# A change to a kernel

A Trainium2 kernel in raw Bass. Each change is traced through the code before it is run; then its result is given, and at the end why.

## The inputs

From the reference program:

~~~python
D_MODEL = 1024
BATCH = 1
SEQ = 1024
DEPTH = 1
N_MEM = 256
EPS = 1e-6
POOL_WINDOWS = (2, 4, 8, 16)
N_POOL_GROUPS = len(POOL_WINDOWS)
POOL_WIDTH = D_MODEL // 2
POOL_GC = POOL_WIDTH // N_POOL_GROUPS
FOX_HEADS = 8
FOX_DH = 64
FOX_WIDTH = FOX_HEADS * FOX_DH
Q_BLOCK = 128
GATE_WIDTH = 2 * D_MODEL
IN_SPLITS = (POOL_WIDTH, POOL_WIDTH + FOX_WIDTH, POOL_WIDTH + 2 * FOX_WIDTH,
             POOL_WIDTH + 3 * FOX_WIDTH, POOL_WIDTH + 3 * FOX_WIDTH + FOX_HEADS)
IN_COLS = POOL_WIDTH + 3 * FOX_WIDTH + FOX_HEADS + GATE_WIDTH
X_HEADS = 4
X_DH = 128
X_WIDTH = X_HEADS * X_DH
D_FF = ((8 * D_MODEL // 3 + 255) // 256) * 256
kernel_name = "hybrid_pool_fox_gated_block"
_drawn_inputs = setup_inputs
def setup_inputs(seed: int = 0) -> dict:
    key = jax.random.key(seed)
    ks = jax.random.split(key, 24)
    f32 = jnp.float32
    def nrm(k, shape, fan_in):
        return jax.random.normal(k, shape, f32) * (fan_in ** -0.5)
    def gain(k, shape):
        return 1.0 + 0.05 * jax.random.normal(k, shape, f32)
    L = DEPTH
    return {
        "x": jax.random.normal(ks[0], (BATCH, SEQ, D_MODEL), f32),
        "mem": jax.random.normal(ks[1], (BATCH, N_MEM, D_MODEL), f32),
        "norm_mix_g": gain(ks[2], (L, D_MODEL)),
        "w_in": nrm(ks[3], (L, D_MODEL, IN_COLS), D_MODEL),
        "b_forget": 3.0 + 0.5 * jax.random.normal(ks[4], (L, FOX_HEADS), f32),
        "b_gate": 0.02 * jax.random.normal(ks[5], (L, GATE_WIDTH), f32),
        "pool_w": nrm(ks[6], (L, N_POOL_GROUPS, POOL_GC, POOL_GC), POOL_GC),
        "pool_scale": gain(ks[7], (L, POOL_WIDTH)),
        "w_pool_out": nrm(ks[8], (L, POOL_WIDTH, D_MODEL), POOL_WIDTH),
        "w_fox_out": nrm(ks[9], (L, FOX_WIDTH, D_MODEL), FOX_WIDTH),
        "w_out": nrm(ks[10], (L, D_MODEL, D_MODEL), D_MODEL),
        "norm_x_g": gain(ks[11], (L, D_MODEL)),
        "norm_mem_g": gain(ks[12], (L, D_MODEL)),
        "w_xq": nrm(ks[13], (L, D_MODEL, X_WIDTH), D_MODEL),
        "w_xkv": nrm(ks[14], (L, D_MODEL, 2 * X_WIDTH), D_MODEL),
        "w_xo": nrm(ks[15], (L, X_WIDTH, D_MODEL), X_WIDTH),
        "norm_ffn_g": gain(ks[16], (L, D_MODEL)),
        "w_ffn_in": nrm(ks[17], (L, D_MODEL, 2 * D_FF), D_MODEL),
        "w_ffn_out": nrm(ks[18], (L, D_FF, D_MODEL), D_FF),
        "norm_final_g": gain(ks[19], (D_MODEL,)),
    }
def setup_inputs(seed=0):
    import zlib
    import numpy as np
    out = dict(_drawn_inputs(seed))
    spreads = {}
    factors = {'b_gate': 8.0, 'norm_x_g': 8.0, 'norm_mem_g': 7.502, 'norm_ffn_g': 8.0}
    for name, (base, spread) in spreads.items():
        noise = np.random.default_rng([zlib.crc32(name.encode()), seed]).standard_normal(out[name].shape)
        drawn = base * np.exp(spread * noise) if base else spread * noise
        out[name] = __import__('jax').numpy.asarray(drawn.astype(out[name].dtype))
    for name, factor in factors.items():
        out[name] = (out[name] * factor).astype(out[name].dtype)
    return out
~~~

## The kernel

This version passes the check below. Parts that the changes do not touch are left out, as marked.

~~~python
from contextlib import ExitStack
import concourse.bass as bass
from concourse import mybir
FP32 = mybir.dt.float32
F32R = mybir.dt.float32r
ALU = mybir.AluOpType
ACT = mybir.ActivationFunctionType
AX = mybir.AxisListType.X
P = 128
S = 1024
D = 1024
T = S // P
KD = D // P
HALF = 512
EPS = 1e-6
WINDOWS = (2, 4, 8, 16)
NG = len(WINDOWS)
PAD = 16
POOL_W = D // 2
HEADS, DH = 8, 64
PAIRS = HEADS // 2
# ... lines 22 to 50 left out
P1, P2, P3, P7, P5, P6, P4 = range(7)
# ... lines 52 to 77 left out
FREED = {P2: "C11", P3: "C12", P7: "U3", P5: "C22", P6: "U2", P4: "C21"}
NF = 16
PAIR_COL = ([COL_G + 2 * P * i for i in range(4)] + [COL_G + D, 0, 2 * P, COL_G + D + 2 * P, COL_G + D + 4 * P]
            + [COL_V, COL_V + 2 * P, COL_Q, COL_K, COL_Q + 2 * P, COL_K + 2 * P, COL_G + D + 6 * P])
GATE_OF = {0: 0, 1: 2, 2: 4, 3: 6, 4: 8, 7: 10, 8: 12, 15: 14}
U_PAIRS, V_PAIRS, QK0, QK_REST = (5, 6), (9, 10), (11, 12), (13, 14)
LAST_PAIR = NF - 1
STEADY = (P1, P2, P3, P6, P5, P7, P4)
# ... lines 86 to 92 stand in the diff
NTH1 = {gq: n for n, gq in enumerate(ORDER1)}
N_STAGE, N_FRONT = len(STAGE), len(ORDER1)
RING1 = 6
LEAD1 = 4
QUADS = ("C11", "C12", "C21", "C22")
# ... lines 98 to 116 stand in the diff
    copied, summed, stored, signed = {}, {}, {}, {}
    nc_, ns_, ng_ = 0, 0, 0
    for n, (g, q) in enumerate(STAGE):
        for what in {P1: ("p1",), P6: ("u2",), P7: ("u3",)}.get(q, ()):
            nc_ += 1
            copied[what, g] = nc_
        for what in summed_at(g, q):
            ns_ += 1
            summed[what, g] = ns_
            if g in GATE_OF and g != LAST_PAIR and what in QUADS:
# ... lines 127 to 135 left out
FX, FEV, FST, FSIG = front_counts()
def front_bank(g, q):
    if g < EARLY:
        return {P2: 4 + g % 2, P3: 4 + 2 * (g % 2), P5: 5 + 2 * (g % 2), P4: 4 + 2 * (g % 2)}.get(q, g)
    x, y, z, w = front_banks(g)
    return {P1: x, P6: x, P7: x, P2: y, P4: y, P3: z, P5: w}[q]
def front_banks(g):
# ... lines 143 to 149 stand in the diff
          w_fox_out, w_out, norm_x_g, norm_mem_g, w_xq, w_xkv, w_xo, norm_ffn_g, w_ffn_in,
          w_ffn_out, norm_final_g, out):
    x2, mem2, out2 = x[0], mem[0], out[0]
    w_in, w_out, w_xq, w_xkv, w_xo = w_in[0], w_out[0], w_xq[0], w_xkv[0], w_xo[0]
# ... lines 154 to 162 left out
    with ctx:
# ... lines 164 to 191 left out
        ident = keep("ident", [P, P])
        ident_r = keep("ident_r", [P, P], F32R)
        mask = keep("mask", [P, P])
        mask_r = keep("mask_r", [P, P], F32R)
        x_t = [place(f"x_t{i}", kb, [P, D]) for i, kb in enumerate((64, 68, 72, 76, 80, 84, 172, 156))]
# ... lines 197 to 215 left out
        d_hi = place("d_hi", 0, [P, NG, S], F32R)
        d_lo = place("d_lo", 16, [P, NG, S], F32R)
        qk_first = place("qk_first", 148, [P, 2, HALF])
        qk_st = place("qk_st", 32, [P, 2, HALF])
# ... lines 220 to 291 left out
        consts_set, small_in, gain_in = sem("consts_set"), sem("small_in"), sem("gain_in")
# ... lines 293 to 295 left out
        f_copied, f_ev, f_signed, def_ev = sem("f_copied"), sem("f_ev"), sem("f_signed"), sem("def_ev")
# ... lines 297 to 302 left out
        d_in, d_hi_ready, d_lo_ready, mix_done, mix_hi, mix_lo = ([sem(f"d_in{i}") for i in range(2)], sem("d_hi_ready"), sem("d_lo_ready"),
# ... lines 304 to 309 left out
        qk_hi, qk_lo, q2_zeroed, negc_loaded = sem("qk_hi"), sem("qk_lo"), sem("q2_zeroed"), [sem(f"negc_loaded{i}") for i in range(3)]
# ... lines 311 to 327 left out
        s_sum, op_hi, op_lo, prod_done = sem("s_sum"), sem("op_hi"), sem("op_lo"), sem("prod_done")
        p1_ready, ev, silu_ready, hid_ready, h_summed, hs_stored = (sem("p1_ready"), sem("ev"), sem("silu_ready"), sem("hid_ready"),
                                                                    sem("h_summed"), sem("hs_stored"))
        quad_in = {q: [sem(f"quad_in_{q}{i}") for i in range(len(GROUPS))] for q in ("B11", "B22")}
        quad_all = {q: sem(f"quad_in_{q}") for q in ("B12", "B21")}
# ... lines 333 to 363 left out
        def half_of(h):
            return slice(h * HALF, (h + 1) * HALF)
        def tile_of(t):
            return slice(t * P, (t + 1) * P)
        slot_hi = [w_hi[(C_XO + 1 + i // 2) % SLOTS][:, half_of(i % 2)] for i in range(6)] + [t[:, :] for t in late_hi]
        slot_lo = [w_lo[(C_XO + 1 + i // 2) % SLOTS][:, half_of(i % 2)] for i in range(6)] + [t[:, :] for t in late_lo]
        front_hi = [w_hi[i // 2][:, half_of(i % 2)] for i in range(RING1)]
        front_lo = [w_lo[i // 2][:, half_of(i % 2)] for i in range(RING1)]
        def front_raw(g, half):
            return raw_f[half] if g % 2 == 0 else w_raw[half][:, :].rearrange("p (k n) -> p k n", n=2 * P)
        def front_operand(g, q):
            if g in (2, 3) and q in (P1, P2):
                return e_raw[g - 2][0 if q == P1 else 1][:, :, :]
            if q in (P1, P2, P4):
                return front_raw(g, 0 if q == P1 else 1)[:, :, P:] if q == P4 else front_raw(g, 0 if q == P1 else 1)[:, :, 0:P]
            return by_k(s_sum1[:, {P7: 0, P6: 1, P3: 2, P5: 3}[q], :])
# ... lines 380 to 386 stand in the diff
        def quadrant(g, i):
            r, h = divmod(i, 2)
            if g in U_PAIRS:
                return u_sb[:, 2 * (g - U_PAIRS[0]) + r, PAD + h * HALF:PAD + (h + 1) * HALF]
            return c_first[:, g, :] if g < EARLY and i == 0 else c_st[:, i, :]
        def stored_row(g, i):
            r, h = divmod(i, 2)
            if g in GATE_OF:
                return gate_dram[GATE_OF[g] + r][:, half_of(h)]
            row = {11: -1, 12: 2, 13: 1, 14: 4}[g] + r
            return qk_dram[row][:, half_of(h)]
# ... lines 398 to 417 left out
        def _(sp):
# ... lines 419 to 439 left out
            def load_front(g):
                sp.wait_ge(op_lo, NTH1[g - 2, P4] + 1)
# ... lines 442 to 444 left out
            def store_c(g, what):
# ... lines 446 to 448 left out
                if g == LAST_PAIR and what != "C11":
                    sp.wait_ge(def_ev, {"C21": 2, "C22": 3, "C12": 4}[what])
                elif g in GATE_OF and g != LAST_PAIR:
                    sp.wait_ge(f_signed, FSIG[what, g])
                else:
                    sp.wait_ge(f_ev, FEV[what, g])
                sp.dma_start(stored_row(g, i), c_first[:, g, :] if g < EARLY and i == 0 else c_st[:, i, :]).then_inc(c_stored[i], 16)
# ... lines 456 to 458 left out
            for t in range(4):
                sp.dma_start(x_t[t][:], x2[tile_of(t), :]).then_inc(x_loaded[t], 16)
            for g in range(2):
                load_first(g, 0)
            for t in range(4, T):
                sp.dma_start(x_t[t][:], x2[tile_of(t), :]).then_inc(x_loaded[t], 16)
# ... lines 465 to 484 left out
            for g in range(EARLY, LAST_PAIR):
# ... lines 486 to 488 left out
                for what in ("C12", "C22", "C21"):
                    store_c(g, what)
                for i in {7: (0, 1), 8: (2,), 9: (3,)}.get(g, ()):
                    store_d(i)
            store_c(LAST_PAIR, "C11")
            def load_qk(p, r):
                which, h = divmod(r, 2)
                i = r % 2
                if (p, r) in ((2, 0), (2, 1)):
                    sp.wait_ge(prod_done, N_STAGE + 3)
                if p > 1 or r >= 2:
                    sp.wait_ge(qk_lo, 8 * p + 2 * r - 2 if r >= 2 else 8 * p - 4 + 2 * r + 2)
# ... lines 501 to 516 stand in the diff
                    store_c(LAST_PAIR, "C21")
                if u == 2:
                    sp.wait_ge(prod_done, N_STAGE + 2)
                    for e in range(2):
                        sp.wait_ge(d_stored[e], 32)
                    for g in range(NG):
# ... lines 523 to 536 stand in the diff
                if u == PAIRS * T:
                    sp.wait_ge(w_used, C_FO)
                    for i in range(4):
                        sp.wait_ge(c_stored[i], 16 * FST[i, LAST_PAIR])
                    for m in range(KD):
                        sp.dma_start(gf[m][:], gate_dram[KD + m]).then_inc(gf_in[m // 4], 16)
                if u in SPLIT_AT:
                    load_raw(SPLIT_AT[u] + 2)
            for n in range(SPLIT_AT[PAIRS * T] + 3, C_FF):
                load_raw(n)
            def load_pair(g):
                if g >= 2:
                    sp.wait_ge(op_lo, N_FRONT + NTH[g - 2, P4] + 1)
# ... lines 550 to 568 left out
            def load_quad(q, i):
                two_, col = {"B11": (0, 0), "B12": (0, 1), "B21": (1, 0), "B22": (1, 1)}[q]
                sp.wait_ge(prod_done, N_FRONT + N_PROD - {"B11": 5, "B22": 4, "B12": 1, "B21": 0}[q])
# ... lines 572 to 597 left out
        def _(pool):
            nc.gpsimd.memset(ident[:], 0.0).then_inc(consts_set, 1)
            nc.gpsimd.memset(mask[:], 0.0).then_inc(consts_set, 1)
            nc.gpsimd.memset(minus_half[:], -0.5).then_inc(consts_set, 1)
            pool.wait_ge(consts_set, 3)
            nc.gpsimd.affine_select(out=ident[:], in_=ident[:], compare_op=ALU.not_equal, fill=1.0, base=0,
                                    pattern=[[-1, P]], channel_multiplier=1).then_inc(consts_set, 1)
            nc.gpsimd.affine_select(out=mask[:], in_=mask[:], compare_op=ALU.is_ge, fill=MASKED, base=0,
                                    pattern=[[-1, P]], channel_multiplier=1).then_inc(consts_set, 1)
            nc.gpsimd.iota(count_i[:], pattern=[[1, PAD]], base=1, channel_multiplier=0).then_inc(consts_set, 1)
# ... lines 608 to 621 left out
            def front_sum(g, i):
# ... lines 623 to 625 left out
                if i == 0:
                    for half in range(2):
                        pool.wait_ge(pair_in[g % 2][half], 16 * (g // 2 + 2))
                    if g:
                        pool.wait_ge(op_lo, NTH1[g - 1, P7] + 1)
# ... lines 631 to 647 left out
            for t in range(4):
                pool.wait_ge(xn_ready, 4 + t + 1)
                nc.gpsimd.tensor_tensor(tok_f[:, t, :], x_t[4 + t][:, 0:HALF], x_t[t][:, 0:HALF], ALU.subtract).then_inc(t_sum, 1)
            nc.gpsimd.memset(f_w[:, :, HEADS:F_ROWS].bitcast(FP32), 0.0).then_inc(consts_set, 1)
            for i in range(4):
                front_sum(0, i)
            for t in range(4):
                pool.wait_ge(unit_done, 12 + t + 1)
                nc.gpsimd.tensor_tensor(tok_f[:, t, :], x_t[4 + t][:, HALF:], tok_f[:, t, :], ALU.subtract).then_inc(t_sum, 1)
            for i in range(4):
                front_sum(1, i)
            for t in range(4):
                pool.wait_ge(unit_done, 16 + t + 1)
                nc.gpsimd.tensor_tensor(tok_f[:, t, :], tok_f[:, t, :], x_t[t][:, HALF:], ALU.subtract).then_inc(t_sum, 1)
# ... lines 662 to 672 left out
            pool.wait_ge(op_lo, NTH1[LAST_PAIR - 1, P4] + 1)
# ... lines 674 to 709 left out
            def w_sums(g):
                for half in range(2):
                    pool.wait_ge(pair_in[g % 2][half], 8 * NF + 16 * (g // 2 + 2))
                if g:
                    pool.wait_ge(op_lo, N_FRONT + NTH[g - 1, P6] + 1)
# ... lines 715 to 766 left out
            for k in range(NJ):
                pool.wait_ge(t_split, 2 * NJ + k + 1)
                nc.gpsimd.tensor_tensor(wq["B12"][:, k, :], wq["B12"][:, k, :], wq["B11"][:, k, :], ALU.add).then_inc(quad_sum, 1)
            for k in range(NJ):
                pool.wait_ge(quad_sum, NJ + k + 1)
                pool.wait_ge(quad_all["B21"], 16 * len(GROUPS))
                nc.gpsimd.tensor_tensor(wq["B11"][:, k, :], wq["B12"][:, k, :], wq["B21"][:, k, :], ALU.subtract).then_inc(quad_sum, 1)
# ... lines 774 to 780 left out
        def _(act):
            def split_hi(n):
# ... lines 783 to 785 left out
                else:
                    act.wait_ge(prod_done, (N_STAGE + 2, N_FRONT, N_STAGE)[n])
                w = width(n)
                nc.scalar.activation(w_hi[n % SLOTS][:, 0:w], w_raw[n % RAWS][:, 0:w], ACT.Copy).then_inc(hi_ready, 1)
            def square(n, src, junk):
                if n:
                    act.wait_ge(ss_ready, n)
                nc.scalar.activation(junk, src, ACT.Square, accum_out=ss[:, n:n + 1]).then_inc(ss_ready, 1)
            def xt_hi_of(n, bank, dst):
                act.wait_ge(xt_done, n + 1)
                nc.scalar.activation(dst, two(bank).rearrange("p (k n) -> p k n", n=P), ACT.Copy).then_inc(xt_hi, 1)
# ... lines 797 to 800 left out
            def front_unit_hi(u):
                q, t, bank = front_unit(u)
                act.wait_ge(unit_done, u + 1)
                if u == 24:
                    act.wait_ge(op_lo, 2 * EARLY)
                nc.scalar.activation(h_hi[q][:, :, tile_of(t)], by_k(ps[:, bank, :]), ACT.Copy).then_inc(unit_hi, 1)
            def front_hi_of(n):
                g, q = ORDER1[n]
                if n >= RING1:
                    act.wait_ge(prod_done, n - RING1 + 1)
                if g < 2 and q in (P1, P2):
                    act.wait_ge(pair_in[g][0 if q == P1 else 1], 16)
                elif g < EARLY and q in (P1, P2):
                    act.wait_ge(raw_loaded[g - 2], 32)
                elif q in (P1, P2, P4):
                    act.wait_ge(pair_in[g % 2][0 if q == P1 else 1], 16 * (g // 2 + 2))
# ... lines 817 to 825 stand in the diff
                                             scale=DH ** -0.5).then_inc(qk_hi, 1)
                    nc.scalar.activation((k1 if which else q1)[p % 2][a][own, half_of(h)], src[own, :], ACT.Copy,
                                         scale=1.0 if which else DH ** -0.5).then_inc(qk_hi, 1)
            def quadrant_ready(g, q):
                if g == LAST_PAIR or not summed_at(g, q):
# ... lines 831 to 833 left out
                if g in GATE_OF:
                    m = GATE_OF[g] + i // 2
                    act.wait_ge(f_ev, FEV[what, g])
                    nc.scalar.activation(quadrant(g, i), quadrant(g, i), ACT.Sigmoid, bias=bg[:, m:m + 1]).then_inc(f_signed, 1)
                if g in QK0 and i < 2:
                    act.wait_ge(f_ev, FEV[what, g])
                    qk_hi_of(0, 2 * (g - QK0[0]) + i, c_st[:, i, :])
            for t in range(3):
                front_square(t)
# ... lines 843 to 854 stand in the diff
            for n, (g, q) in enumerate(STAGE):
                if q == P1:
                    act.wait_ge(prod_done, n + 1)
                    if g:
                        act.wait_ge(f_ev, FEV["C11", g - 1])
                    nc.scalar.activation(p1_t[:], ps[:, front_bank(g, q), :], ACT.Copy).then_inc(f_copied, 1)
                if q == P6:
                    act.wait_ge(prod_done, n + 1)
                    if g:
                        act.wait_ge(f_ev, FEV["C12", g - 1])
                    nc.scalar.activation((u2_last if g == LAST_PAIR else u2_t)[:], ps[:, front_bank(g, q), :],
                                         ACT.Copy).then_inc(f_copied, 1)
                if q == P7:
                    act.wait_ge(prod_done, n + 1)
                    if g:
                        act.wait_ge(f_ev, FEV["C21", g - 1])
                    nc.scalar.activation(u3_t[:], ps[:, front_bank(g, q), :], ACT.Copy).then_inc(f_copied, 1)
                if q == P1 and g - 1 in V_PAIRS:
# ... lines 873 to 875 left out
                    for i in range(4):
# ... lines 877 to 879 left out
                        nc.scalar.activation(v_sb[:, 4 * h:4 * h + 4, c0:c0 + P], by_k(ps[:, front_banks(g - 1)[i], :]),
                                             ACT.Copy).then_inc(v_copied, 1)
                for u in UNITS_AFTER.get(n, ()):
                    front_unit_hi(u)
                if n == 8:
                    act.wait_ge(f_w_step, 2)
                    nc.scalar.activation(f_w[:, :, 0:HEADS], f_raw[:], ACT.Copy).then_inc(f_w_step, 1)
# ... lines 887 to 889 left out
                    quadrant_ready(*STAGE[n - 1])
                if (g, q) == (1, P7):
                    act.wait_ge(f_moved, 1)
# ... lines 893 to 911 stand in the diff
                    for s in range(4):
                        act.wait_ge(c_stored[s], 16 * FST[s, LAST_PAIR])
                nc.scalar.activation(o_sb[:, v // T, tile_of(v % T)], ps[:, 6, 0:P], ACT.Copy).then_inc(pv_copied, 1)
            def o_hi_of(p):
                act.wait_ge(pv_copied, T * (p + 1))
                nc.scalar.activation(o_hi[p][:], o_sb[:, p, :], ACT.Copy).then_inc(o_hi_ready, 1)
            for u in range(PAIRS * T + 1):
                p, i = divmod(u, T)
                if u in SPLIT_AT:
                    split_hi(SPLIT_AT[u])
# ... lines 922 to 924 left out
                def copy_groups(part):
                    for g, (a, j0, n) in part:
                        act.wait_ge(pt_done, groups_before(u - 1) + g + 1)
                        nc.scalar.activation(prob_t[:, a, j0 * P:(j0 + n) * P], ps[:, 4 + g % 2, 0:n * P],
                                             ACT.Copy).then_inc(pt_copied, 1)
                copy_groups(groups[:2])
                if u < PAIRS * T:
                    n = (i + 1) * P
                    for a in range(2):
                        act.wait_ge(sc_biased, 2 * u + a + 1)
                        nc.scalar.activation(prob[u % 2][:, a, 0:n], prob[u % 2][:, a, 0:n], ACT.Exp,
# ... lines 936 to 945 stand in the diff
                        act.wait_ge(mix_done, m + 1)
                    else:
# ... lines 948 to 957 stand in the diff
            o_hi_of(PAIRS - 1)
            for m in (6, 7):
                act.wait_ge(gf_in[1], 64)
                nc.scalar.activation(gf[m][:], gf[m][:], ACT.Sigmoid, bias=bg[:, KD + m:KD + m + 1]).then_inc(gate_ready, 1)
            for j in range(4):
                split_hi(C_FO + 3 + j)
                for m in (2 * j, 2 * j + 1):
                    act.wait_ge(z_sum, m + 1)
                    nc.scalar.activation(z_hi[:, m, :], gf[m][:], ACT.Copy).then_inc(z_hi_ready, 1)
# ... lines 967 to 979 left out
            for s in range(10):
# ... lines 981 to 985 left out
                if s in (2, 4):
                    act.wait_ge(w_used, C_XK + s)
                    nc.scalar.activation(xk_hi[:, s - 2:s, :], ps[:, s // 2 - 1, :].rearrange("p (h m) -> p h m", m=MEM),
                                         ACT.Copy).then_inc(kv_hi, 1)
                if s == 8:
                    act.wait_ge(w_used, C_XQ)
                    for t in range(2):
                        nc.scalar.activation(xv_hi[:, t, :], ps[:, 4 + t, :], ACT.Copy).then_inc(kv_hi, 1)
                if s >= 2:
                    xt_hi_of(XT_CROSS + s - 2, cross_banks(s - 2), hx_hi[:, :, tile_of(s - 2)])
            def xpt_hi_of(h, half):
                act.wait_ge(xpt_done, 2 * h + half + 1)
                nc.scalar.activation(xpt_hi[:], ps[:, 4:6, :], ACT.Copy).then_inc(xpt_hi_ready, 1)
            def xo_hi_of(h, half):
                act.wait_ge(xpv_done, 2 * h + half + 1)
                nc.scalar.activation(xo_hi[:, h, half_of(half)], ps[:, 6 + half, :], ACT.Copy).then_inc(xo_hi_ready, 1)
            def xq_hi_of(h, half):
# ... lines 1003 to 1006 left out
                nc.scalar.activation(xq_hi[:, half_of(half)], ps[:, half, :], ACT.Copy).then_inc(xq_hi_ready, 1)
# ... lines 1008 to 1033 left out
            def operand_hi(n):
                g, q = ORDER[n]
                if n >= RING:
                    act.wait_ge(prod_done, N_FRONT + n - RING + 1)
# ... lines 1038 to 1041 left out
                if q in (P1, P2, P4):
                    act.wait_ge(pair_in[g % 2][0 if q == P1 else 1], 8 * NF + 16 * (g // 2 + 2))
                else:
                    act.wait_ge(s_sum, 4 * NF + 4 * g + {P7: 1, P6: 2, P3: 3, P5: 4}[q])
                nc.scalar.activation(by_k(slot_hi[n % RING]), operand(g, q), ACT.Copy).then_inc(op_hi, 1)
            def unit_hi_of(u):
                q, t, bank = unit_of(u)
                act.wait_ge(unit_done, 28 + u + 1)
                nc.scalar.activation(hf_hi[q][:, :, tile_of(t)], by_k(ps[:, bank, :]), ACT.Copy).then_inc(unit_hi, 1)
# ... lines 1051 to 1067 left out
            def silu_of(j, i):
                act.wait_ge(ev, EV[("C11", "C22", "C21", "C12")[i], 2 * j])
                nc.scalar.activation(gbuf[:, i, :], gbuf[:, i, :], ACT.Silu).then_inc(silu_ready, 1)
            def split2_hi(n):
# ... lines 1072 to 1074 left out
                else:
                    act.wait_ge(prod_done, N_FRONT + NTH[PAIRS_F - 1, P7] + 1)
                    act.wait_ge(op_lo, N_FRONT + N_PROD)
                act.wait_ge(s_in[n % SLOTS2], 16 * (n // SLOTS2 + 1))
                nc.scalar.activation(s2_hi[n % SLOTS2][:], s_raw(n % SLOTS2), ACT.Copy).then_inc(s_split_hi, 1)
# ... lines 1080 to 1085 left out
                nc.scalar.activation(t2_hi[n % SLOTS2][:], wq[T_AT[i]][:, k, :], ACT.Copy).then_inc(t_split_hi, 1)
            for n, (g, q) in enumerate(ORDER):
                if q == P1:
                    act.wait_ge(prod_done, N_FRONT + n + 1)
# ... lines 1090 to 1093 left out
                    nc.scalar.activation(p1_sb[g % 2][:], ps[:, n % 8, :], ACT.Copy).then_inc(p1_ready, 1)
# ... lines 1095 to 1105 left out
            for n in range(SLOTS2, STEPS):
                split2_hi(n)
                if NJ + 3 <= n < NJ + 7:
                    t = n - NJ - 3
                    act.wait_ge(step_done, NJ)
                    nc.scalar.activation(p1_f[:, t, :], ps[:, BANKS2[0][t], :], ACT.Copy).then_inc(p1f_ready, 1)
                if n == NJ + 3:
                    act.wait_ge(hs_stored, 32 * NJ)
                if NJ + 3 <= n < NJ + 7:
                    i = n - NJ - 3
                    a, half = divmod(i, 2)
                    act.dma_start(xf[:, 4 * a:4 * a + 4, half_of(half)],
                                  xr_dram[4 * a:4 * a + 4, :, half_of(half)].rearrange("t p n -> p t n")).then_inc(x_loaded[i], 16)
# ... lines 1119 to 1122 left out
        def _(dve):
# ... lines 1124 to 1138 left out
            def minus_hi(out, a, hi, done):
                nc.vector.tensor_tensor(out, a, hi.bitcast(FP32), ALU.subtract).then_inc(done, 1)
# ... lines 1141 to 1143 left out
            dve.wait_ge(consts_set, 6)
# ... lines 1145 to 1149 left out
            def front_unit_lo(u):
                q, t, bank = front_unit(u)
                dve.wait_ge(unit_hi, u + 1)
                if u == 24:
                    dve.wait_ge(c_stored[0], 16 * EARLY)
                minus_hi(h_lo[q][:, :, tile_of(t)], by_k(ps[:, bank, :]), h_hi[q][:, :, tile_of(t)], unit_lo)
            def front_lo_of(n):
                dve.wait_ge(op_hi, n + 1)
                minus_hi(by_k(front_lo[n % RING1]), front_operand(*ORDER1[n]), by_k(front_hi[n % RING1]), op_lo)
            def quadrant_free(g, i):
                if g in U_PAIRS or g < EARLY and i == 0:
# ... lines 1161 to 1163 left out
                before = [e for e in range(EARLY if i == 0 else 0, g) if (i, e) in FST]
                if before:
                    dve.wait_ge(c_stored[i], 16 * FST[i, before[-1]])
            def front_evict(n, g, q):
                y, z, w = (ps[:, front_bank(g, b), :] for b in (P2 if q == P2 else P4, P3, P5))
                if q == P2:
                    dve.wait_ge(prod_done, n + 1)
# ... lines 1171 to 1177 stand in the diff
                    quadrant_free(g, 1)
                    dve.wait_ge(f_ev, FEV["U4", g])
                    nc.vector.tensor_tensor(quadrant(g, 1), z, u2_t[:], ALU.add).then_inc(f_ev, 1)
                if q == P7:
                    dve.wait_ge(f_copied, FX["u3", g])
                    quadrant_free(g, 3)
                    nc.vector.tensor_tensor(quadrant(g, 3), w, u3_t[:], ALU.add).then_inc(f_ev, 1)
                if q == P4:
                    dve.wait_ge(prod_done, n + 1)
                    quadrant_free(g, 2)
                    nc.vector.tensor_tensor(quadrant(g, 2), u3_t[:], y, ALU.subtract).then_inc(f_ev, 1)
# ... lines 1189 to 1199 left out
            def log_sigmoid(part):
# ... lines 1201 to 1209 left out
                if 2 <= part < 6:
                    quarter = slice((part - 2) * 2 * P, (part - 1) * 2 * P)
                    fstep(nc.vector.reciprocal(f_d[:, quarter], f_b[:, quarter]))
                if part == 6:
                    fstep(nc.vector.tensor_tensor(f_d[:], f_d[:], f_c[:], ALU.mult))
                    fstep(nc.vector.tensor_tensor(f_d[:], f_d[:], f_e[:], ALU.mult))
                if part == 7:
# ... lines 1217 to 1219 left out
                if part == 8:
                    fstep(nc.vector.scalar_tensor_tensor(out=f_d[:], in0=f_a[:], scalar=0.0, in1=f_d[:],
                                                         op0=ALU.min, op1=ALU.subtract))
                    fstep(nc.vector.memset(f_b[:], 1.0))
# ... lines 1224 to 1230 stand in the diff
                ins.then_inc(win_step, 1)
                dve.wait_ge(win_step, steps[0])
            def window(g, e):
                src = win[(e - 1) % 2] if e else u_sb[:, g, :]
                if e == 0 and g % 2 == 0:
                    dve.wait_ge(f_ev, FEV["C21", U_PAIRS[g // 2]])
                step(nc.vector.tensor_tensor(win[e % 2][:, PAD:], src[:, PAD:], src[:, PAD - (1 << e):PAD + S - (1 << e)], ALU.add))
            def less_token(g):
                w = WINDOWS[g]
                u, src, d = u_sb[:, g, :], win[g % 2], pooled[g % 2]
                if g >= 2:
                    dve.wait_ge(d_stored[g % 2], 16)
                step(nc.vector.scalar_tensor_tensor(out=d[:], in0=src[:, PAD:], scalar=1.0 / w, in1=u[:, PAD:],
                                                    op0=ALU.mult, op1=ALU.subtract))
                step(nc.vector.tensor_tensor(d[:, 0:w], src[:, PAD:PAD + w], inv_count[:, 0:w], ALU.mult))
                nc.vector.tensor_tensor(d[:, 0:w], d[:, 0:w], u[:, PAD:PAD + w], ALU.subtract).then_inc(d_ready, 1)
# ... lines 1247 to 1256 stand in the diff
                    else:
                        nc.vector.scalar_tensor_tensor(out=q2[p % 2][a][own, half_of(h)], in0=src[own, :], scalar=DH ** -0.5,
                                                       in1=q1[p % 2][a][own, half_of(h)].bitcast(FP32),
                                                       op0=ALU.mult, op1=ALU.subtract).then_inc(qk_lo, 1)
            def zero_q2(i):
                for a in range(2):
                    other = slice((1 - a) * DH, (2 - a) * DH)
                    nc.vector.memset(q2[i][a][other, :].bitcast(FP32), 0.0).then_inc(q2_zeroed, 1)
            def token_less(t):
                dve.wait_ge(t_sum, t + 1)
                nc.vector.tensor_tensor(x_t[4 + t][:, 0:HALF], x_t[4 + t][:, HALF:], x_t[4 + t][:, 0:HALF],
                                        ALU.subtract).then_inc(t3_ready, 1)
            for t in range(3):
                front_norm(t)
# ... lines 1271 to 1282 stand in the diff
            for n, (g, q) in enumerate(STAGE):
                if (g, q) == (U_PAIRS[0], P1):
                    dve.wait_ge(negc_stored, 16)
# ... lines 1286 to 1289 left out
                if (g, q) == (QK0[0], P1):
                    for i in range(2):
                        dve.wait_ge(d_stored[i], 32)
                    zero_q2(0)
                front_evict(n, g, q)
                for u in UNITS_AFTER.get(n, ()):
# ... lines 1296 to 1321 left out
            def last_pair(d):
                dve.wait_ge(prod_done, N_STAGE + d + 1)
                bank = ps[:, 7, :]
                if d == 0:
                    dve.wait_ge(f_copied, FX["u2", LAST_PAIR])
# ... lines 1327 to 1334 left out
                if d == 3:
                    quadrant_free(LAST_PAIR, 1)
                    nc.vector.tensor_tensor(c_st[:, 1, :], bank, u2_last[:], ALU.add).then_inc(def_ev, 1)
            def pool_gated(v):
                c, h = divmod(v, 2)
                if v % 4 < 3:
                    dve.wait_ge(po_done, 3 * (v // 4) + v % 4 + 1)
                else:
                    dve.wait_ge(w_used, C_PO + v // 4 + 1)
                dve.wait_ge(g_in[v % 2], 16 * (v // 2 + 1))
                nc.vector.tensor_tensor(za[c][:, half_of(h)], ps[:, 7, :], g_st[:, v % 2, :], ALU.mult).then_inc(za_done, 1)
# ... lines 1346 to 1353 stand in the diff
                for a in range(2 if u < PAIRS * T else 0):
                    h = 2 * p + a
                    dve.wait_ge(sc_done, 2 * u + a + 1)
                    dve.wait_ge(negc_loaded[h % 3], 16 * (h // 3 + 1))
                    if u >= 2:
                        dve.wait_ge(pt_done, groups_before(u - 1))
# ... lines 1360 to 1366 stand in the diff
                    nc.vector.reciprocal(prob_inv[:, b, a:a + 1], prob_sum[:, b, a:a + 1]).then_inc(inv_ready, 1)
                    dve.wait_ge(inv_ready, 2 * u + a + 1)
                    nc.vector.tensor_scalar(prob[b][:, a, 0:n], prob[b][:, a, 0:n], prob_inv[:, b, a:a + 1], None,
# ... lines 1370 to 1389 stand in the diff
            for j in range(4):
                for c in range(2):
                    m = 2 * j + c
# ... lines 1393 to 1408 left out
            def add(t, n, earlier, outs, used, turns=0):
# ... lines 1410 to 1415 left out
                nc.vector.tensor_tensor(xr[:, t, half_of(n)], ps[:, t, :], xr[:, t, half_of(n)], ALU.add).then_inc(xr_added, 1)
# ... lines 1417 to 1539 left out
            def evict(g, q):
# ... lines 1541 to 1543 left out
                if q == P2:
                    dve.wait_ge(prod_done, N_FRONT + NTH[g, P2] + 1)
# ... lines 1546 to 1549 left out
                    nc.vector.tensor_tensor(c11, bank_of(g, P2), p1, ALU.add).then_inc(ev, 1)
                    if up:
                        multiplied(j, 0, EV["C11", g])
                if q == P6:
                    dve.wait_ge(prod_done, N_FRONT + NTH[g, P6] + 1)
                    nc.vector.tensor_tensor(u2_sb[:], bank_of(g, P6), p1, ALU.add).then_inc(ev, 1)
                    dve.wait_ge(ev, EV["U2", g])
                    nc.vector.tensor_tensor(u3_sb[:], bank_of(g, P7), u2_sb[:], ALU.add).then_inc(ev, 1)
                    nc.vector.tensor_tensor(u2_sb[:], bank_of(g, P5), u2_sb[:], ALU.add).then_inc(ev, 1)
                    dve.wait_ge(ev, EV["U3", g])
                    nc.vector.tensor_tensor(c22, bank_of(g, P5), u3_sb[:], ALU.add).then_inc(ev, 1)
                    dve.wait_ge(ev, EV["U4", g])
                    nc.vector.tensor_tensor(c12, bank_of(g, P3), u2_sb[:], ALU.add).then_inc(ev, 1)
# ... lines 1563 to 1565 left out
                if q == P4:
                    dve.wait_ge(prod_done, N_FRONT + NTH[g, P4] + 1)
                    nc.vector.tensor_tensor(c21, u3_sb[:], bank_of(g, P4), ALU.subtract).then_inc(ev, 1)
# ... lines 1569 to 1645 left out
        def _(pe):
# ... lines 1647 to 1670 left out
            def front_unit_of(u):
# ... lines 1672 to 1682 left out
                elif u == 25:
                    pe.wait_ge(f_ev, FEV["C22", 0])
                elif u >= 8:
                    pe.wait_ge(unit_lo, u - 1)
                src = front_source(u)
# ... lines 1688 to 1690 left out
            def front_product(n, bank, k0, k1):
# ... lines 1692 to 1697 left out
                if k1 == 4:
                    last.then_inc(prod_done, 1)
            def forget_products():
                pe.wait_ge(consts_set, 7)
# ... lines 1702 to 1709 left out
            def v_transposes(g):
                pe.wait_ge(f_ev, FEV["C21", g])
# ... lines 1712 to 2027 left out
            def unit(u):
                q, t, bank = unit_of(u)
                if u < 8:
                    pe.wait_ge(xn_ready, N_FFN + t + 1)
                    src = xn_a4[t][:, half_of(u % 2)]
                else:
                    pe.wait_ge(unit_lo, 28 + u - 3)
                    i = (u - 8) % 5
                    if i == 0:
                        pe.wait_ge(xn_ready, N_FFN + 4 + t + 1)
                        src = xn_b2[t % 2][:, HALF:]
                    else:
                        pe.wait_ge(t_sum, 12 + 4 * t + i)
                        src = tok_t[:, i - 1, :]
# ... lines 2042 to 2107 left out
def kernel(**inputs):
# ... lines 2109 to 2113 left out
    for name in _INS:
        a = np.ascontiguousarray(inputs[name])
        arrays[f"in_{name}"] = a
        args.append(nc.dram_tensor(f"in_{name}", a.shape, mybir.dt.from_np(a.dtype), kind="ExternalInput").ap())
    args.append(nc.dram_tensor("out_x", (1, S, D), FP32, kind="ExternalOutput").ap())
    build(nc, *args)
    return run_bass_kernel_spmd(nc, [arrays], core_ids=[0]).results[0]["out_x"]
~~~

## The check

Each version is built for the chip and then run in the instruction-level simulator with its race detector on. The run must end, and the outputs must be finite and agree with the reference within bounds. A version can fail by a data race, a semaphore race, a deadlock, NaN or inf, wrong values, a read of memory that it has not written, or a refusal by the build. The simulator fills memory that was never written with NaN and refuses most reads of bytes that still belong to an earlier tile. The race detector takes semaphore waits and drains, with what follows from them, as order. Queue order serves between TensorE's matmuls and transposes, except in the row-tile case below; on another engine it does not order a compute instruction's write after an earlier compute instruction's read, whatever the distance. It also counts as data races, when nothing orders them, two engines on one PSUM bank and 32-partition quadrant, reads included; two matmuls from different row tiles of one tiling mode into one bank and quadrant; and two Pool instructions in which different Q7 cores both read or both write the same 16 partitions, the cores being counted from each operand's start partition. A wait on an engine's compute instruction covers its earlier compute instructions. Most reads of SBUF or PSUM bytes last written under another tensor's name are refused, padding included.

## Change 1, to the kernel above

~~~diff
--- before.py
+++ after.py
@@ -86,7 +86,7 @@
 EARLY = 4
 STAGE = ([(g, q) for g in range(EARLY) for q in (P1, P2)]
          + [(0, P3), (0, P5), (0, P6), (0, P7), (1, P3), (1, P5), (0, P4), (1, P6), (1, P7), (1, P4)]
-         + [(g, q) for g in (2, 3) for q in (P3, P5, P6, P7, P4)]
+         + [(g, q) for g in (2, 3) for q in (P3, P6, P5, P7, P4)]
          + [(g, q) for g in range(EARLY, LAST_PAIR) for q in STEADY] + [(LAST_PAIR, q) for q in (P1, P2, P6)])
 DEFER = (P7, P4, P5, P3)
 ORDER1 = STAGE + [(LAST_PAIR, q) for q in DEFER]
@@ -98,19 +98,20 @@
 T_UNITS = ("B22", "T1", "T2", "T3", "T4")
 UNITS_AFTER = {2: (8, 9), 3: (10, 11), 4: (12, 13), 5: (14, 15), 7: (16, 17), 8: (18, 19), 9: (20, 21, 22, 23),
                12: (24, 25), 13: (26, 27)}
-UNITS_FOR = {(0, P1): 7, (0, P2): 8, (0, P3): 12, (0, P5): 16, (0, P6): 20, (0, P7): 24, (0, P4): 28}
+UNITS_FOR = {(0, P1): 4, (0, P2): 8, (0, P3): 12, (0, P5): 16, (0, P6): 20, (0, P7): 24, (0, P4): 28}
 SPLITS_IN = {0: (3,), 2: (4, 5), 3: (6,), 4: (7,), 5: (8,), 6: (9,), 7: (10, 11), 9: (12,), 10: (13, 14), 11: (15,), 12: (16,), 13: (17,)}
-SPLIT_AT = {4: 0, 9: 1, 10: 2, 12: 3, 18: 4, 23: 5, 28: 6, 32: 7}
-FIRST_FILL = (2, 2, 2, 2, 1, 0, 1, 1, 0, 1, 1, 0, 1, 0, 1, 0, 1, 0, 1, 1, 2, 1, 2, 1)
-DEFER_DONE = {0: 0, 1: 1, 4: 2, 8: 3}
-MIXED_IN = {9: (0, 1), 10: (2, 3, 4), 11: (5, 6, 7)}
+SPLIT_AT = {4: 0, 8: 1, 10: 2, 12: 3, 18: 4, 23: 5, 28: 6, 32: 7}
+FIRST_FILL = (2, 2, 2, 2, 1, 0, 1, 1, 0, 1, 1, 0, 1, 1, 0, 1, 1, 1, 1, 1, 1, 1, 1, 1, 0, 2, 2, 2, 2)
+DEFER_DONE = {0: 0, 1: 1, 4: 2, 7: 3}
+MIXED_IN = {8: (0,), 9: (1, 2), 10: (3, 4), 11: (5, 6, 7)}
 FILL = [0]
 for part in range(8 * T):
-    FILL.append(FILL[-1] + (FIRST_FILL[part] if part < 24 else (2, 2, 1, 1, 2)[(part - 24) % 5]))
+    FILL.append(FILL[-1] + (FIRST_FILL[part] if part < 29 else (2, 2, 1, 1, 2)[(part - 24) % 5]))
 GATED_IN = {part: v for part in range(24, 8 * T) for v in range(16) if FILL[part] <= 24 + 4 * v + 3 < FILL[part + 1]}
+SPLIT_HI = {1: (0, 0, 1), 2: (0, 1, 2), 3: (1, 0, 1), 4: (1, 1, 2), 5: (2, 0, 2), 6: (3, 0, 2)}
 MIX_BANK = (3, 7, 1)
 def summed_at(g, q):
-    return {P2: ("C11",), P6 if g < EARLY else P5: ("U4", "C12"), P7: ("C22",), P4: ("C21",)}.get(q, ())
+    return {P2: ("C11",), P6 if g < 2 else P5: ("U4", "C12"), P7: ("C22",), P4: ("C21",)}.get(q, ())
 def splits_in(n):
     return SPLITS_IN.get(n, (n + LEAD1,) if 14 <= n < N_FRONT - LEAD1 else ())
 def front_counts():
@@ -143,7 +144,7 @@
     return (2, 3, 6, 7) if g % 2 else (0, 1, 4, 5)
 def front_unit(u):
     if u < 8:
-        return ("B11", "B21")[u % 2], u // 2, u
+        return ("B11", "B21")[u // 4], u % 4, u
     i, t = divmod(u - 8, 4)
     return T_UNITS[i], t, 6 + u % 2 if u < 24 else (0, 5)[u % 2]
 def build(nc, x, mem, norm_mix_g, w_in, b_forget, b_gate, pool_w, pool_scale, w_pool_out,
@@ -380,7 +381,7 @@
         def front_source(u):
             q, t, bank = front_unit(u)
             if u < 8:
-                return x_t[t][:, half_of(u % 2)]
+                return x_t[t][:, half_of(u // 4)]
             if q == "B22":
                 return x_t[4 + t][:, HALF:]
             return x_t[4 + t][:, 0:HALF] if q == "T3" else tok_f[:, t, :]
@@ -501,16 +502,17 @@
                 else:
                     for s in range(4):
                         sp.wait_ge(c_stored[s], 16 * FST[s, QK_REST[1]])
+                    sp.wait_ge(prod_done, N_STAGE)
                 sp.dma_start((qk_first if p == 1 else qk_st)[:, i, :], qk_dram[3 * which + p - 1][:, half_of(h)]).then_inc(qk_in[i], 16)
             def load_gate(v):
                 if v >= 2:
                     sp.wait_ge(za_done, v - 1)
                 c, h = divmod(v, 2)
                 sp.dma_start(g_st[:, v % 2, :], gate_dram[c][:, half_of(h)]).then_inc(g_in[v % 2], 16)
+            for r in range(2):
+                load_qk(1, r)
             load_raw(0)
             load_raw(1)
-            for r in range(2):
-                load_qk(1, r)
             for u in range(PAIRS * T + 1):
                 p, i = divmod(u, T)
                 if u == 1:
@@ -523,14 +525,14 @@
                         sp.dma_start(d_lo[:, g, :].bitcast(FP32), d_dram[g]).then_inc(d_in[g // 2], 16)
                 if u == 4:
                     store_c(LAST_PAIR, "C22")
-                if u == 8:
+                if u == 7:
                     store_c(LAST_PAIR, "C12")
                     for v in range(2):
                         load_gate(v)
-                if i in (0, 2) and p + 1 < PAIRS:
-                    load_qk(p + 1, i // 2 + 2)
-                if i in (4, 6) and p + 2 < PAIRS:
-                    load_qk(p + 2, i // 2 - 2)
+                if i in (3, 5) and p + 1 < PAIRS:
+                    load_qk(p + 1, (i + 1) // 2)
+                if i in (6, 7) and p + 2 < PAIRS:
+                    load_qk(p + 2, i - 6)
                 for part in (2 * u, 2 * u + 1):
                     if part in GATED_IN and GATED_IN[part] < 14:
                         load_gate(GATED_IN[part] + 2)
@@ -817,9 +819,9 @@
                 else:
                     act.wait_ge(s_sum, 4 * g + {P7: 1, P6: 2, P3: 3, P5: 4}[q])
                 nc.scalar.activation(by_k(front_hi[n % RING1]), front_operand(g, q), ACT.Copy).then_inc(op_hi, 1)
-            def qk_hi_of(p, r, src):
+            def qk_hi_of(p, r, src, a0=0, a1=2):
                 which, h = divmod(r, 2)
-                for a in range(2):
+                for a in range(a0, a1):
                     own, other = slice(a * DH, (a + 1) * DH), slice((1 - a) * DH, (2 - a) * DH)
                     if which == 0:
                         nc.scalar.activation(q1[p % 2][a][other, half_of(h)], src[own, :], ACT.Copy,
@@ -843,12 +845,12 @@
             front_unit_hi(0)
             front_unit_hi(1)
             front_square(3)
-            for u in range(2, 6):
+            front_unit_hi(2)
+            front_hi_of(0)
+            front_unit_hi(3)
+            front_hi_of(1)
+            for u in range(4, 8):
                 front_unit_hi(u)
-            front_hi_of(0)
-            front_hi_of(1)
-            front_unit_hi(6)
-            front_unit_hi(7)
             front_hi_of(2)
             front_square(4)
             front_square(5)
@@ -893,19 +895,20 @@
                     act.wait_ge(unit_lo, 28)
                     for h in range(2):
                         nc.scalar.activation(f_b[:, half_of(h)], ps[F_ROWS:F_ROWS + HEADS, 5 * h, :], ACT.Copy).then_inc(f_moved, 1)
-                if (g, q) == (2, P5):
+                if (g, q) == (2, P6):
                     act.wait_ge(f_step, 4)
                     nc.scalar.activation(f_c[:], f_b[:], ACT.Exp).then_inc(f_moved, 1)
-                if (g, q) == (2, P6):
+                if (g, q) == (2, P5):
                     act.wait_ge(f_step, 5)
                     nc.scalar.activation(f_e[:], f_d[:], ACT.Ln).then_inc(f_moved, 1)
                 for m in splits_in(n):
                     front_hi_of(m)
+                if n == 40:
+                    act.wait_ge(consts_set, 7)
+                    nc.scalar.activation(ident_r[:], ident[:], ACT.Copy).then_inc(consts_set, 1)
+                    nc.scalar.activation(mask_r[:], mask[:], ACT.Copy).then_inc(consts_set, 1)
                 if n < 2:
                     front_square(n + 6)
-            act.wait_ge(consts_set, 7)
-            nc.scalar.activation(ident_r[:], ident[:], ACT.Copy).then_inc(consts_set, 1)
-            nc.scalar.activation(mask_r[:], mask[:], ACT.Copy).then_inc(consts_set, 1)
             def pv_copy(v):
                 act.wait_ge(pv_done, v + 1)
                 if v == 2 * T:
@@ -936,10 +939,9 @@
                                              bias=neg_max[:, u % 2, a:a + 1], scale=-1.0,
                                              accum_out=prob_sum[:, u % 2, a:a + 1]).then_inc(exp_ready, 1)
                 copy_groups(groups[2:])
-                if u in (8, 9):
-                    act.wait_ge(d_in[u - 8], 32)
-                    for g in (2 * u - 16, 2 * u - 15):
-                        nc.scalar.activation(d_hi[:, g, :], d_lo[:, g, :].bitcast(FP32), ACT.Copy).then_inc(d_hi_ready, 1)
+                if 4 <= u < 8:
+                    act.wait_ge(d_in[(u - 4) // 2], 32)
+                    nc.scalar.activation(d_hi[:, u - 4, :], d_lo[:, u - 4, :].bitcast(FP32), ACT.Copy).then_inc(d_hi_ready, 1)
                 for m in MIXED_IN.get(u, ()):
                     g, h = divmod(m, 2)
                     if m < 7:
@@ -948,10 +950,10 @@
                         act.wait_ge(w_used, C_PW + 1)
                     nc.scalar.activation(d_hi[:, g, half_of(h)], ps[:, MIX_BANK[m % 3], :], ACT.Copy,
                                          scale=ps_scale[:, g:g + 1]).then_inc(mix_hi, 1)
-                if u < 3 * T and i % 2 == 0:
-                    e = i // 2
+                if u < 3 * T and i in SPLIT_HI:
+                    e, a0, a1 = SPLIT_HI[i]
                     act.wait_ge(qk_in[e % 2], 16 * (2 * p + e // 2 + 1))
-                    qk_hi_of(p + 1, e, (qk_st if p else qk_first)[:, e % 2, :])
+                    qk_hi_of(p + 1, e, (qk_st if p else qk_first)[:, e % 2, :], a0, a1)
                 if u in (27, 28, 29):
                     o_hi_of(u - 27)
             pv_copy(PAIRS * T - 1)
@@ -1171,7 +1173,7 @@
                     dve.wait_ge(f_copied, FX["p1", g])
                     quadrant_free(g, 0)
                     nc.vector.tensor_tensor(quadrant(g, 0), y, p1_t[:], ALU.add).then_inc(f_ev, 1)
-                if q == (P6 if g < EARLY else P5):
+                if q == (P6 if g < 2 else P5):
                     dve.wait_ge(prod_done, n + 1)
                     dve.wait_ge(f_copied, FX["u2", g])
                     nc.vector.tensor_tensor(u2_t[:], w, u2_t[:], ALU.add).then_inc(f_ev, 1)
@@ -1224,7 +1226,7 @@
                 if part == 9:
                     nc.vector.tensor_tensor_scan(out=f_c[:], data0=f_b[:], data1=f_d[:], initial=0.0,
                                                  op0=ALU.mult, op1=ALU.subtract).then_inc(f_step, 1)
-            LOG_AT = {(2, P3): 0, (2, P5): 1, (2, P7): 2, (2, P4): 3, (3, P3): 4, (3, P5): 5, (3, P6): 6, (3, P7): 7, (3, P4): 8, (4, P1): 9}
+            LOG_AT = {(2, P3): 0, (2, P6): 1, (2, P7): 2, (2, P4): 3, (3, P3): 4, (3, P6): 5, (3, P5): 6, (3, P7): 7, (3, P4): 8, (4, P1): 9}
             steps = [0]
             def step(ins):
                 steps[0] += 1
@@ -1247,10 +1249,10 @@
             POOL_AT = {(7, P2): (0, 0), (7, P6): (1, 0), (7, P5): (1, 1), (8, P1): (2, 0), (8, P2): (2, 1), (8, P3): (2, 2),
                        (8, P5): (3, 0), (8, P7): (3, 1), (8, P4): (3, 2), (9, P1): (3, 3)}
             LESS_AT = {(7, P3): 0, (7, P7): 1, (8, P6): 2, (9, P2): 3}
-            def qk_lo_of(p, r, src):
+            def qk_lo_of(p, r, src, a0=0, a1=2):
                 which, h = divmod(r, 2)
-                dve.wait_ge(qk_hi, 12 * p + (4, 8, 10, 12)[r])
-                for a in range(2):
+                dve.wait_ge(qk_hi, 12 * p + (4, 8, 10, 12)[r] - (2 if a1 == 1 else 0))
+                for a in range(a0, a1):
                     own, other = slice(a * DH, (a + 1) * DH), slice((1 - a) * DH, (2 - a) * DH)
                     if which:
                         minus_hi(k1[p % 2][a][other, half_of(h)], src[own, :], k1[p % 2][a][own, half_of(h)], qk_lo)
@@ -1271,12 +1273,11 @@
             front_unit_lo(0)
             front_unit_lo(1)
             front_norm(3)
-            for u in range(2, 6):
+            front_unit_lo(2)
+            front_lo_of(0)
+            for u in range(3, 8):
                 front_unit_lo(u)
-            front_lo_of(0)
             front_lo_of(1)
-            front_unit_lo(6)
-            front_unit_lo(7)
             front_lo_of(2)
             front_norm(4)
             front_norm(5)
@@ -1346,8 +1347,6 @@
             def o_lo_of(p):
                 dve.wait_ge(o_hi_ready, p + 1)
                 minus_hi(o_lo[p][:], o_sb[:, p, :], o_hi[p][:], o_lo_ready)
-            dve.wait_ge(f_ev, FEV["C11", LAST_PAIR])
-            zero_q2(1)
             for u in range(PAIRS * T + 1):
                 p, i = divmod(u, T)
                 b, n = u % 2, (i + 1) * P
@@ -1360,7 +1359,7 @@
                     nc.vector.tensor_tensor_reduce(out=prob[b][:, a, 0:n], in0=two(2 * a)[:, 0:n], in1=negc[h % 3][:, 0:n],
                                                    scale=-1.0, scalar=HIGHEST, op0=ALU.add, op1=ALU.min,
                                                    accum_out=neg_max[:, b, a:a + 1]).then_inc(sc_biased, 1)
-                if 2 * u in GATED_IN:
+                if 2 * u in GATED_IN and i >= 4:
                     pool_gated(GATED_IN[2 * u])
                 for a in range(2 if u < PAIRS * T else 0):
                     dve.wait_ge(exp_ready, 2 * u + a + 1)
@@ -1370,20 +1369,26 @@
                                             ALU.mult).then_inc(prob_ready, 1)
                 if u in DEFER_DONE:
                     last_pair(DEFER_DONE[u])
-                if u in (8, 9):
-                    for g in (2 * u - 16, 2 * u - 15):
-                        dve.wait_ge(d_hi_ready, g + 1)
-                        minus_hi(d_lo[:, g, :], d_lo[:, g, :].bitcast(FP32), d_hi[:, g, :], d_lo_ready)
+                if u == 1:
+                    dve.wait_ge(f_ev, FEV["C11", LAST_PAIR])
+                    zero_q2(1)
+                if 5 <= u < 9:
+                    g = u - 5
+                    dve.wait_ge(d_hi_ready, g + 1)
+                    minus_hi(d_lo[:, g, :], d_lo[:, g, :].bitcast(FP32), d_hi[:, g, :], d_lo_ready)
                 for m in MIXED_IN.get(u, ()):
                     g, h = divmod(m, 2)
                     dve.wait_ge(mix_hi, m + 1)
                     nc.vector.scalar_tensor_tensor(out=d_lo[:, g, half_of(h)], in0=ps[:, MIX_BANK[m % 3], :],
                                                    scalar=ps_scale[:, g:g + 1], in1=d_hi[:, g, half_of(h)].bitcast(FP32),
                                                    op0=ALU.mult, op1=ALU.subtract).then_inc(mix_lo, 1)
+                if 2 * u in GATED_IN and i < 4:
+                    pool_gated(GATED_IN[2 * u])
                 if 2 * u + 1 in GATED_IN:
                     pool_gated(GATED_IN[2 * u + 1])
-                if u < 3 * T and i % 2 == 0:
-                    qk_lo_of(p + 1, i // 2, (qk_st if p else qk_first)[:, (i // 2) % 2, :])
+                if u < 3 * T and i - 1 in SPLIT_HI:
+                    e, a0, a1 = SPLIT_HI[i - 1]
+                    qk_lo_of(p + 1, e, (qk_st if p else qk_first)[:, e % 2, :], a0, a1)
                 if u in (27, 28, 29):
                     o_lo_of(u - 27)
             o_lo_of(PAIRS - 1)
~~~

### Trace

1. Inventory, in diff order.
- STAGE: groups 2 and 3 run P3, P6, P5, P7, P4.
- Tables: UNITS_FOR, SPLIT_AT, FIRST_FILL (24 to 29 entries), DEFER_DONE, MIXED_IN, new SPLIT_HI; summed_at moves "U4","C12" to P5 from g = 2.
- front_unit/front_source: units 0 to 7 run B11 for four tokens, then B21.
- SP: load_qk(1, r) goes ahead of load_raw with a prod_done wait; C12 store and gate loads go to u = 7; later load_qk trips move.
- ACT: partial qk_hi_of, a new front order, Exp/Ln labels, ident_r/mask_r at n == 40, d_hi one group per u in 4 to 7, mixes retimed.
- DVE: the mirror of these; zero_q2(1) at u = 1; pool_gated later when i < 4.

2. Front units. `("B11", "B21")[u // 4], u % 4, u`. Unit 3 is B11 token 3, unit 7 is B21 token 3. P1 reads B11 and needs unit_lo 4; the new constant is 4. P2 needs 8. The source `half_of(u // 4)` matches. Banks 0 to 7 hold one unit each; P1 of group 0 writes bank 0, drained by unit_lo 1, and P2 writes bank 4, drained by unit_lo 5. Does the PE wait for the right token norm? That wait is in the left-out lines after `def front_unit_of(u)`. A wait written on t gives 1, 2, 3, 4 for units 0 to 3 and is right; one written on u // 2 would be short. This stays open.

3. Front order. ACT runs units 0, 1, square 3, unit 2, front_hi 0, unit 3, front_hi 1, units 4 to 7, front_hi 2. DVE runs lo 0, 1, norm 3, lo 2, front_lo 0, lo 3 to 7, front_lo 1, 2. DVE's front_lo 0 waits op_hi 1, given after ACT unit 2. ACT unit 3 needs token 3's norm, which needs square 3, already issued. Each counter rises in index order, and no cycle forms.

4. STAGE for g = 2: P3 bank 4, P6 bank 2, P5 bank 5, P7 bank 2, P4 bank 4. ACT copies bank 2 to u2_t at P6 after C12 of g - 1. DVE's U4 block now sits at P5, waits `prod_done, n + 1` and FX["u2", g], and reads bank 5 and, for C12, bank 4, both complete. For g < 2 the order stays P3, P5, P6, and the block stays at P6. summed_at has the same split, so the FEV counts follow. g = 3 repeats with banks 3, 6, 7.

5. Forget chain. Position 2 in g = 2 was P5 and is now P6; position 3 was P6 and is now P5. ACT's Exp and Ln, and LOG_AT, are relabelled by the same positions. DVE's part 1 at (2, P6) has no eviction ahead of it, as P6 evicts nothing for g >= 2. ACT's Ln at (2, P5) needs f_step 5, from a DVE part no later than before; the new DVE block at P5 waits for P6's copy, which ACT issued before Exp.

6. ident_r at n == 40. The f_w memset is Pool's seventh increment of those printed; ACT waits for 7 and then raises to 8 and 9. The copies move earlier only, into `keep` tensors, and Pool wrote ident before count 7.

7. Fill counts. FILL runs: [4] 8, [8] 11, [10] 12, [12] 13, [16] 16, [18] 18, [20] 20, [22] 22, [24] 24, [25] 24, [26] 26, [27] 28, [28] 30, [29] 32. From part 29 on both versions agree at 32. Taking four fills per deferred product, these end at 4, 8, 12, 16, in u = 0, 1, 4, 7, as DEFER_DONE says. Mix m is fill 16 + m: u = 8 has mixes 0, 1; u = 9 has 2, 3; u = 10 has 4, 5; u = 11 has 6, 7. MIXED_IN evicts 0; 1, 2; 3, 4; 5, 6, 7. Mix 3 reuses bank 3 in u = 9 after mix 0 is evicted in u = 8; mixes 4 to 7 need evictions 1 to 4, each from an earlier u. No starvation.

8. Mix bank 3 at u = 8. Scores of head a use `two(2 * a)[:, 0:n]`; at u = 7, n = 1024, so DVE reads bank 3 for a = 1. Mix 0 is now in part 16, the first part of u = 8; before it was in u = 9. Is it ordered after sc_biased 16? Scores of u = 8 into bank 2 need that wait, so a fill issued after both heads' scores is covered. The PE loop is left out; open but plausible. From u = 8 to 11, n <= 512 keeps scores out of banks 1 and 3, and all mixes are evicted by u = 11.

9. Weights. split_hi(1) at u = 8 waits prod_done N_FRONT, met by part 15 in u = 7. split_hi(0) waits N_STAGE + 2, met in u = 1.

10. d_hi at u = 4 to 7. ACT waits d_in[0] 32, whose load followed prod_done N_STAGE + 2. d_hi lies at 0 to 16 KiB, d_lo at 16 to 32, qk_st at 32 with a wait for N_STAGE + 3. Do deferred products 3 or 4 still read 0 to 16 KiB? The operand placements are left out; the wait pattern suggests that space is freed in rising address, which would clear it. DVE's d_lo for g runs at u = 5 + g after d_hi_ready g + 1; mix 2g comes at u = 8 + g, later.

11. qk counters. Per r, qk_hi adds 4, 4, 2, 2. DVE's wait for (r = 0, a = 0) is 12p + 2, for the rest of r = 0 12p + 4, for r = 1 12p + 6 and 12p + 8, then 10 and 12. These are ACT's running totals. SP: r = 2 at i = 3 needs qk_lo 8(p + 1) + 2, finished by DVE at i = 3; r = 3 at i = 5 needs DVE i = 5; (p + 2, 0) at i = 6 and (p + 2, 1) at i = 7 likewise. ACT reads r = 2 at i = 5 and r = 3 at i = 6. The last half lands at DVE i = 7, before the next pair's scores.

12. load_qk(1, r) early: c_stored through group 14 plus `sp.wait_ge(prod_done, N_STAGE)`; all feeders are independent of SP's later work. The explicit wait stands in for what load_raw gave. Gate loads at u = 7 follow def_ev 4, but precede load_qk(2, 1)'s wait of qk_lo 16; if g_st shared qk_first's bytes that would race. g_st's address is left out.

13. zero_q2(1) at u = 1 keeps its f_ev wait. Its first companion write, qk_lo of pair 1, is DVE at u = 2 on the other partitions; PE first needs it at u = 8.

14. pool_gated. v ends in parts 26, 28, 30, 33, 35, 38, 40, 43, 45, 48, 50, and so on. The moved ones are 38, 48 and 50 (u = 19, 24, 25). Now exp_ready of u precedes za_done, and exp needs the first two transpose groups of u - 1. Part 39 starts v = 6 and needs za_done 6; this holds if those groups come before part 2u + 1 on PE, as DVE's placement suggests. Every v ends exactly at a part's end, so no single part waits on itself.

15. Weighing. Every printed count agrees. The riskiest new access is mix 0 into bank 3 at u = 8, closed on the printed side by DVE's `.then_inc(sc_biased, 1)` if PE's scores wait precedes the fill. The token wait, d_hi's space and g_st's space also rest on left-out lines, none showing a fault. The forecast is a pass with moderate confidence; a data race is the main alternative.

Verdict before the run: it passes the check (chance of passing: 70 in 100).

### Result

The version passed the check. It also gave the right result on a Trainium2 chip.

## Why change 1 passed

A near version deadlocked:

~~~text
DeadlockException: Deadlock detected!
simulate(): machine quiescent with 11 timeline(s) still parked — deadlock:
  Core 0: DVE waits for ACT, ACT waits for DVE.
  Core 0: DVE is stuck at I-4333 (TensorTensor, kernel.py:1142): op_hi (Sem220) is 23 and must be >= 24. ACT I-1820 (Activation, kernel.py:821) would add 1, but comes 2 instructions after I-1817, where ACT is stuck; 242 more instructions would add to it.
  Core 0: ACT is stuck at I-1817 (Activation, kernel.py:903): f_step (Sem134) is 4 and must be >= 5. DVE I-4341 (TensorScalarPtr, kernel.py:1208) would add 1, but comes 5 instructions after I-4333, where DVE is stuck; 12 more instructions would add to it.
[cut]
~~~

From that version to this one:

~~~diff
--- before.py
+++ after.py
@@ -896,8 +896,8 @@
                     for h in range(2):
                         nc.scalar.activation(f_b[:, half_of(h)], ps[F_ROWS:F_ROWS + HEADS, 5 * h, :], ACT.Copy).then_inc(f_moved, 1)
-                if (g, q) == (2, P5):
+                if (g, q) == (2, P6):
                     act.wait_ge(f_step, 4)
                     nc.scalar.activation(f_c[:], f_b[:], ACT.Exp).then_inc(f_moved, 1)
-                if (g, q) == (2, P6):
+                if (g, q) == (2, P5):
                     act.wait_ge(f_step, 5)
                     nc.scalar.activation(f_e[:], f_d[:], ACT.Ln).then_inc(f_moved, 1)
@@ -1227,5 +1227,5 @@
                     nc.vector.tensor_tensor_scan(out=f_c[:], data0=f_b[:], data1=f_d[:], initial=0.0,
                                                  op0=ALU.mult, op1=ALU.subtract).then_inc(f_step, 1)
-            LOG_AT = {(2, P3): 0, (2, P5): 1, (2, P7): 2, (2, P4): 3, (3, P3): 4, (3, P5): 5, (3, P6): 6, (3, P7): 7, (3, P4): 8, (4, P1): 9}
+            LOG_AT = {(2, P3): 0, (2, P6): 1, (2, P7): 2, (2, P4): 3, (3, P3): 4, (3, P6): 5, (3, P5): 6, (3, P7): 7, (3, P4): 8, (4, P1): 9}
             steps = [0]
             def step(ins):
~~~

The tightest place is the forget-gate handshake in group 2. Moving P6 ahead of P5 in `STAGE` gives (2, P3) n = 18, (2, P6) n = 19 and (2, P5) n = 20. The labels move too: `if (g, q) == (2, P6)` for Exp, `(2, P5)` for Ln, and `(2, P6): 1` in `LOG_AT`.

At n = 19 ACT waits `f_step, 4`, runs Exp and then `front_hi_of(23)`. That raises `op_hi` to 24, the value `front_lo_of(23)` needs. Ln waits `f_step, 5` only at n = 20, when DVE's part 1 belongs to n = 19.

The near version kept the old labels. Ln therefore came at n = 19, ahead of both Exp and `front_hi_of(23)`, while DVE part 1 stood at n = 20. The message shows the ring. ACT I-1817 waits with `f_step` at 4 for 5, which DVE I-4341 would supply. DVE I-4333 waits with `op_hi` at 23 for 24, which ACT I-1820 would supply. Each increment stands behind the other engine's stuck instruction.

The deciding rule comes from the code and the message: each queue runs its waits in order. The body of part 1 is left out; the message supplies its increment.

The trace in hindsight. The forecast was right. Step 5 went to the deciding place and saw that the labels follow the positions, but it closed on "from a DVE part no later than before". It never counted `splits_in(19) = (23,)` or the `op_hi` 24 that DVE needs at n = 19. Step 15 then called mix 0 into bank 3 the riskiest access, which the near run does not bear out.

Steps 2, 8, 10 and 12 rested on left-out lines: the token wait, PE's scores wait, the space of `d_hi` and the space of `g_st`. Step 14 also assumed the PE order. The pass settles these for the checker. The right result on the chip agrees.

To carry over. When a stage order is permuted and side work on two engines is keyed by stage label, recompute each label's position. Then check in both queues that every wait on one semaphore comes after the increments the other engine needs first.
